# A change to a kernel

A Trainium2 kernel in raw Bass. Each change is traced through the code before it is run; then its result is given, and at the end why.

## The inputs

From the reference program:

~~~python
D_MODEL = 2048
BATCH = 1
SEQ = 128
DEPTH = 1
DEC_BATCH = 1
DEC_SEQ = 512
PAST_LEN = 256
GRID_W = 64
N_HEADS = 16
Q_LORA = 512
KV_LORA = 256
D_NOPE = 128
D_ROPE = 64
D_V = 128
ROPE_FREQS = D_ROPE // 4
ROPE_BASE = 10000.0
Q_BLOCK = 128
GM_WIDTH = 2048
GM_GROUPS = 8
GM_GC = GM_WIDTH // GM_GROUPS
CHUNK = 128
N_EXPERTS = 16
D_FF_EXPERT = D_MODEL // 2
EC_FACTOR = 2
IN_SPLITS = (Q_LORA, KV_LORA, D_ROPE, GM_WIDTH, GM_WIDTH, D_MODEL, D_MODEL)
IN_WIDTH = sum(IN_SPLITS)
EPS = 1e-6
kernel_name = "hybrid_mla_gmlp_ec_diffusion_step"
_drawn_inputs = setup_inputs
def setup_inputs(seed: int = 0) -> dict:
    key = jax.random.key(seed)
    ks = jax.random.split(key, 32)
    f = jnp.float32
    nrm = lambda k, shape, s: jax.random.normal(k, shape, f) * s
    L, D, H = DEPTH, D_MODEL, N_HEADS
    return {
        'x_prompt': nrm(ks[0], (BATCH, SEQ, D), 1.0),
        'x_sample': nrm(ks[1], (DEC_BATCH, DEC_SEQ, D), 1.0),
        'c': nrm(ks[2], (DEC_BATCH, D), 1.0),
        'cache_ckv': nrm(ks[3], (DEC_BATCH, L, PAST_LEN, KV_LORA), 1.0),
        'cache_krope': nrm(ks[4], (DEC_BATCH, L, PAST_LEN, D_ROPE), 1.0),
        'c_ctx': nrm(ks[5], (D,), 1.0),
        'g_attn': 1.0 + nrm(ks[6], (L, D), 0.02),
        'g_ffn': 1.0 + nrm(ks[7], (L, D), 0.02),
        'w_ada': nrm(ks[8], (L, D, 6 * D), 0.5 * D ** -0.5),
        'b_ada': nrm(ks[9], (L, 6 * D), 0.02),
        'w_in': nrm(ks[10], (L, D, IN_WIDTH), D ** -0.5),
        'g_qa': 1.0 + nrm(ks[11], (L, Q_LORA), 0.02),
        'w_qb': nrm(ks[12], (L, Q_LORA, H * (D_NOPE + D_ROPE)), Q_LORA ** -0.5),
        'g_kv': 1.0 + nrm(ks[13], (L, KV_LORA), 0.02),
        'w_uk': nrm(ks[14], (L, KV_LORA, H, D_NOPE), KV_LORA ** -0.5),
        'w_uv': nrm(ks[15], (L, KV_LORA, H, D_V), KV_LORA ** -0.5),
        'w_o_mla': nrm(ks[16], (L, H * D_V, D), (H * D_V) ** -0.5),
        'g_sgu': 1.0 + nrm(ks[17], (L, GM_WIDTH), 0.02),
        'w_s': nrm(ks[18], (L, GM_GROUPS, CHUNK, CHUNK), CHUNK ** -0.5),
        'b_s': 1.0 + nrm(ks[19], (L, GM_GROUPS, CHUNK), 0.02),
        'w_o_gm': nrm(ks[20], (L, GM_WIDTH, D), GM_WIDTH ** -0.5),
        'w_out': nrm(ks[21], (L, D, D), D ** -0.5),
        'w_router': nrm(ks[22], (L, D, N_EXPERTS), D ** -0.5),
        'w_e1': nrm(ks[23], (L, N_EXPERTS, D, D_FF_EXPERT), D ** -0.5),
        'w_e3': nrm(ks[24], (L, N_EXPERTS, D, D_FF_EXPERT), D ** -0.5),
        'w_e2': nrm(ks[25], (L, N_EXPERTS, D_FF_EXPERT, D), D_FF_EXPERT ** -0.5),
        'g_final': 1.0 + nrm(ks[26], (D,), 0.02),
    }
def setup_inputs(seed=0):
    import zlib
    import numpy as np
    out = dict(_drawn_inputs(seed))
    spreads = {}
    factors = {'cache_ckv': 8.0,
     'cache_krope': 8.0,
     'g_attn': 2.893,
     'g_ffn': 8.0,
     'g_qa': 8.0,
     'w_qb': 2.703,
     'g_kv': 2.708,
     'w_uk': 3.105,
     'g_sgu': 8.0,
     'b_s': 8.0,
     'g_final': 2.896}
    for name, (base, spread) in spreads.items():
        noise = np.random.default_rng([zlib.crc32(name.encode()), seed]).standard_normal(out[name].shape)
        drawn = base * np.exp(spread * noise) if base else spread * noise
        out[name] = __import__('jax').numpy.asarray(drawn.astype(out[name].dtype))
    for name, factor in factors.items():
        out[name] = (out[name] * factor).astype(out[name].dtype)
    return out
~~~

## The kernel

This version passes the check below. Parts that the changes do not touch are left out, as marked.

~~~python
from contextlib import ExitStack
import numpy as np
import concourse.bass as bass
from concourse import mybir
ALU = mybir.AluOpType
ACT = mybir.ActivationFunctionType
AX = mybir.AxisListType
F32 = mybir.dt.float32
F32R = mybir.dt.float32r
U32 = mybir.dt.uint32
P = 128
D = 2048
KT = D // P
N_CTX, N_LAT = 128, 512
N_TOK = N_CTX + N_LAT
TT = N_TOK // P
N_PAST = 256
Q_LORA, KV_LORA, D_ROPE = 512, 256, 64
# ... lines 19 to 22 left out
KVR = KV_LORA + D_ROPE
GROUPS, GC = 8, D // 8
EXPERTS, D_FF = 16, D // 2
CAP_LAT, CAP_CTX = 2 * N_LAT // EXPERTS, 2 * N_CTX // EXPERTS
SLOTS = CAP_LAT + CAP_CTX
NC = 512
# ... lines 29 to 40 left out
        self.landed = landed
        self.hi, self.split, self.used = sem(f"{name}_hi"), sem(f"{name}_split"), sem(f"{name}_used")
        self.n_stage, self.n_w = n_stage, n_w
class Map:
    def __init__(self, nc, at):
        self.nc, self.at = nc, at
    def new(self, name, shape, dtype):
        size = 4 * int(np.prod(shape[1:]))
        t = self.nc.alloc_sbuf_tensor_at(name, list(shape), dtype, offset=self.at)
        self.at += (size + 31) // 32 * 32
        assert self.at <= SBUF_TO, (name, self.at)
        return t
def phase_semaphores(ctx, nc, M):
    made = []
    ctx.callback(lambda: M.finished.append(made))
    def sem(name):
        made.append(nc.alloc_semaphore(name))
        return made[-1]
# ... lines 59 to 62 left out
def load_piece(sp, st, n, slot, dst, src):
    sp.wait_ge(st.split, n + 1)
    sp.dma_start(dst, src).then_inc(st.landed[slot], 16)
def piece_hi(act, st, n, slot, uses, dst, src):
    act.wait_ge(st.landed[slot], 16 * uses)
    act.wait_ge(st.used, n + 1)
    act.activation(dst, src, ACT.Copy).then_inc(st.hi, 1)
def piece_lo(dve, st, n, dst, src, hi):
    dve.wait_ge(st.hi, n + 1)
    dve.tensor_tensor(dst, src, hi.bitcast(F32), ALU.subtract).then_inc(st.split, 1)
# ... lines 73 to 76 left out
def pool_wait(pool, sem, value, passed):
    pool.wait_ge(sem, value)
    pool.sem_inc(passed, 1)
def x_tile(I, t):
    return I["x_prompt"][0] if t == 0 else I["x_sample"][0, bass.ts(t - 1, P), :]
def dense_piece(pe, st, n, g, wslot, W, x_hi, x_lo, acc, acc_ready, acc_free, evacuated, width=NC):
# ... lines 83 to 92 left out
    ins.then_inc(st.used, 1)
def wait_acc(engine, st, acc_ready, c, t):
    if t < TT - 1:
        engine.wait_ge(acc_ready, (TT - 1) * c + t + 1)
    else:
        engine.wait_ge(st.used, st.n_w + KG * c + KG)
A1 = 8
def phase_front(nc, M, I, W, O):
    m = Map(nc, M.phase_at)
    hT_at = m.at
    M.hT_hi = m.new("hT_hi", [P, KT, N_TOK], F32R)
    M.hT_lo = m.new("hT_lo", [P, KT, N_TOK], F32R)
    M.hT_end = m.at
    half = 4 * (KT // 2) * N_TOK
    raw = Map(nc, hT_at + half)
    x_row = [raw.new(f"x_row{b}", [P, D], F32) for b in range(2)]
    raw = Map(nc, hT_at + 3 * half)
# ... lines 110 to 115 left out
    M.qk_at = m.at
# ... lines 117 to 132 left out
    M.qaT_hi, M.qaT_lo = (m.new(f"qaT_{h}", [P, KG, N_TOK], F32R) for h in ("hi", "lo"))
    m.at = kr_at
    M.krT_hi, M.krT_lo = (m.new(f"krT_{h}", [P, N_KEY], F32R) for h in ("hi", "lo"))
# ... lines 136 to 141 left out
    m.at = kr_at + 2 * 4 * N_KEY
# ... lines 143 to 157 left out
    M.hw_raw = Map(nc, W.at).new("hw_raw", [P, 2, HW_ALL], F32)
    first = Map(nc, M.phase_at)
    M.ckvT = first.new("ckvT", [P, 2, N_KEY], F32)
    M.ckvT_hi, M.ckvT_lo = (first.new(f"ckvT_{h}", [P, 2, N_KEY], F32R) for h in ("hi", "lo"))
    M.hw_in, M.kv_full, M.kv_in = [M.pool_sem("hw_in0"), M.pool_sem("hw_in1")], M.pool_sem("kv_full_in"), M.pool_sem("kv_in")
# ... lines 163 to 170 left out
    with ExitStack() as ctx:
        sem = phase_semaphores(ctx, nc, M)
        ps = [ctx.enter_context(nc.psum_tensor(f"i_ps{b}", [P, NC], F32)) for b in range(8)]
# ... lines 174 to 182 left out
        x_mod, h_hi, h_lo = sem("x_mod"), sem("h_hi"), sem("h_lo")
# ... lines 184 to 192 left out
        M.front_stored = [(st_sem[t], 16 * n_stores(N_CH)) for t in range(TT)] + [(mod_out, 64 * BLOCKS)]
        q_sq, q_var, q_std, q_inv, q_hat, q_tr, q_hi, q_lo = (sem(f"q_{n}") for n in ("sq", "var", "std", "inv", "hat", "tr", "hi", "lo"))
        k_sq, k_var, k_std, k_inv, k_hat, k_tr, k_hi, k_lo = (sem(f"k_{n}") for n in ("sq", "var", "std", "inv", "hat", "tr", "hi", "lo"))
        rot_part, rot = sem("k_rot_part"), sem("k_rot")
        g_sq, g_sum, g_var, g_std, g_inv, g_hat, g_mm, g_mix, g_tr, g_ev = (
            sem(f"gm_{n}") for n in ("sq", "sum", "var", "std", "inv", "hat", "mm", "mix", "tr", "ev"))
# ... lines 199 to 208 left out
        def _(sp):
            def load_x(t):
                if t >= 3:
                    sp.wait_ge(x_tr, 4 * (t - 2))
                sp.dma_start(x_row[t % 3][:], x_tile(I, t)).then_inc(x_in[t % 3], 16)
            def load_ada(n):
                if n >= 4:
                    sp.wait_ge(a_used, n - 3)
                sp.dma_start(W.stage[:, n % 4, :], I["w_ada1"][n // A1, n % A1]).then_inc(a_in[n % 4], 16)
# ... lines 218 to 223 left out
            def load_ada2(n):
# ... lines 225 to 228 left out
                sp.dma_start(W.stage[:, n % 2, :], I["w_ada2"][n // KT, n % KT]).then_inc(b_landed[n % 2], 16)
# ... lines 230 to 261 left out
        def _(pool):
            pool.memset(M.ident[:], 0.0).then_inc(ident0, 1)
# ... lines 264 to 296 left out
            pool.wait_ge(h_lo, KT)
            pool.dma_start(bias2[:], I["b_ada2"][0]).then_inc(b_in, 16)
            for dst, src in ((g_q[:], I["g_qa"].to_broadcast((P, Q_LORA))), (g_kv[:], I["g_kv"].to_broadcast((P, KV_LORA))),
                             (table[:], I["rope_rows"].rearrange("(t p) n -> p t n", p=P))):
                pool.dma_start(dst, src).then_inc(consts, 16)
# ... lines 302 to 307 left out
            pool.dma_start(O["new_ckv"][0, 0], ev[:, 0, 0:KV_LORA]).then_inc(ctx_out, 16)
# ... lines 309 to 339 left out
            for dst, src in ((M.krT_hi, M.kvT_hi_d[:, 2, :]), (M.krT_lo, M.kvT_lo_d[:, 2, :])):
                pool.dma_start(dst[:], src).then_inc(back_in, 16)
            for dst, src in ((M.qaT_hi, M.qaT_hi_d), (M.qaT_lo, M.qaT_lo_d)):
                for t in range(TT):
                    pool.dma_start(dst[:, :, bass.ts(t, P)], src[t].rearrange("p (j n) -> p j n", j=KG)).then_inc(back_in, 16)
# ... lines 345 to 356 left out
        def _(act):
            def norm(t):
# ... lines 359 to 363 left out
                act.activation(st[:, 2, t:t + 1], st[:, 1, t:t + 1], ACT.Sqrt).then_inc(x_std, 1)
            def turned(t):
                for q in range(2):
                    act.wait_ge(x_tr, 4 * t + q + 1)
                    act.activation(xT[:, 4 * q:4 * q + 4, bass.ts(t, P)], ps[q][:].rearrange("p (j n) -> p j n", j=4),
                                   ACT.Copy).then_inc(ev_act, 1)
            def rows(g):
# ... lines 371 to 373 left out
                act.activation(mod_rows[:], ps[5 + g % 2][:, 0:2 * P], ACT.Copy).then_inc(a_rows, 1)
            def modulated(g):
                for k in range(KG * g, KG * g + KG):
                    act.wait_ge(x_mod, 2 * k + 2)
                    act.activation(M.hT_hi[:, k, :], xT[:, k, :], ACT.Copy).then_inc(h_hi, 1)
            def dense_hi(n):
# ... lines 380 to 382 left out
                act.activation(w_piece(W.hi, n), draw[n % 2][:, 0:KG * WIDTH[n // KG]], ACT.Copy).then_inc(d_hi, 1)
# ... lines 384 to 400 left out
            def q_turned():
                for t in range(TT):
# ... lines 403 to 405 left out
                    act.activation(stg[t % 2][0][:], ps[6 + t % 2][:], ACT.Copy).then_inc(q_hi, 1)
            def k_turned():
                for t in range(KEYT):
# ... lines 409 to 417 left out
                    act.activation(stg[b][0][:, 0:3 * P], ps[6 + b][:, 0:3 * P] if t < TT else past[:, t - TT, :], ACT.Copy).then_inc(k_hi, 1)
            def gm_turned(i):
                for t in range(TT):
# ... lines 421 to 424 left out
                    act.activation(gmT[:, t], ps[6 + n % 2][:].rearrange("p (j n) -> p j n", j=KG), ACT.Copy).then_inc(g_ev, 1)
            def root(var, std, stats):
                act.wait_ge(var, 1)
                act.activation(stats[:, 2, :], stats[:, 1, :], ACT.Sqrt).then_inc(std, 1)
# ... lines 429 to 432 left out
            act.activation(c_st[:, :, 0:2], csil[:].rearrange("p s t -> p t s"), ACT.Copy).then_inc(c_ok, 1)
# ... lines 434 to 462 left out
        def _(dve):
# ... lines 464 to 492 left out
            def modulated(g):
                for k in range(KG * g, KG * g + KG):
                    dve.wait_ge(h_hi, k + 1)
                    dve.tensor_tensor(M.hT_lo[:, k, :], xT[:, k, :], M.hT_hi[:, k, :].bitcast(F32), ALU.subtract).then_inc(h_lo, 1)
# ... lines 497 to 518 left out
            def squares(done, n, src, dst):
                if n:
                    dve.wait_ge(done, n)
                dve.scalar_tensor_tensor(junk[:, 0:src.shape[-1]], src, 1.0, src, ALU.mult, ALU.mult, accum_out=dst).then_inc(done, 1)
            def inverse(std, inv, stats):
                dve.wait_ge(std, 1)
                dve.reciprocal(stats[:, 3, :], stats[:, 2, :]).then_inc(inv, 1)
                dve.wait_ge(inv, 1)
# ... lines 527 to 540 left out
            def k_norm():
# ... lines 542 to 547 left out
                raw = ev[:, :, KV_LORA:KVR]
                dve.tensor_tensor(kr_cos[:], raw, table[:, :, 0:D_ROPE], ALU.mult).then_inc(rot_part, 1)
# ... lines 550 to 632 left out
        def _(pe):
# ... lines 634 to 660 left out
            def dense(c, g, t):
# ... lines 662 to 666 left out
                for j in range(KG):
                    k = KG * g + j
                    if c == 0 and t == 0:
                        pe.wait_ge(h_lo, k + 1)
# ... lines 671 to 676 left out
            def sum_rows(b):
                pe.wait_ge(b_acc, 2 * KT * (b + 1))
# ... lines 679 to 695 left out
            def k_turn(t):
# ... lines 697 to 704 left out
                pe.transpose(ps[6 + t % 2][:, 2 * P:3 * P], kr[:, t, :], M.ident[:]).then_inc(k_tr, 1)
# ... lines 706 to 776 left out
def phase_heads(nc, M, I, W):
    m = Map(nc, W.at + 4 * 2 * HW_ALL)
    raw = M.hw_raw
# ... lines 780 to 789 left out
    M.x_raw_at = M.phase_at + 4 * (2 * KT + KG) * N_TOK
    M.x_raw = Map(nc, M.x_raw_at).new("xT_raw", [P, 2, KG, N_TOK], F32)
    M.proj_w_in, M.proj_x_in = [M.pool_sem(f"proj_w_in{b}") for b in range(4)], [M.pool_sem(f"proj_x_in{b}") for b in range(2)]
# ... lines 793 to 804 left out
    with ExitStack() as ctx:
        sem = phase_semaphores(ctx, nc, M)
        pair = [ctx.enter_context(nc.psum_tensor(f"h_ps{b}", [P, 2, NC], F32)) for b in range(4)]
# ... lines 808 to 814 left out
        M.o_out = o_out
# ... lines 816 to 832 left out
        def cols(u):
            return slice(2 * (u % 2), 2 * (u % 2) + 1)
        @block.sync
        def _(sp):
# ... lines 837 to 842 left out
            for a in range(HEADS):
                if a + 3 < HEADS:
                    next_head(a + 3)
                if a == HEADS - 2:
                    sp.wait_ge(pv, HEADS)
                    for n in range(KG):
                        sp.dma_start(W.stage[:, n, :], I["w_o_gm"][0, n]).then_inc(M.proj_w_in[n], 16)
# ... lines 850 to 857 left out
        def _(act):
            def weights(n):
# ... lines 860 to 864 left out
                act.activation(part_hi[:, b, 0:split_width(n)], raw[:, b, 0:split_width(n)], ACT.Copy).then_inc(w_hi, 1)
            def evac_qn(n):
                act.wait_ge(pq, n + 1)
                act.activation(qn[n % 2][0][:].rearrange("p (c n) -> p c n", c=2), pair[0][:, :, 0:N_TOK // 2], ACT.Copy).then_inc(e_hi, 1)
            def evac_qr(n):
                act.wait_ge(rot_sum, 2 * (n // 2) + 2)
                act.activation(qr[n % 2][own(n), :], rot[n // 2 % 2][own(n), :], ACT.Copy).then_inc(e_hi, 1)
            def evac_kn(n):
                act.wait_ge(pk, n + 1)
                act.activation(kn[n % 2][0][:].rearrange("p (c n) -> p c n", c=2), pair[0][:, :, 0:N_KEY // 2], ACT.Copy).then_inc(e_hi, 1)
            def evac_v(n):
                act.wait_ge(pv, n + 1)
                act.activation(v[n % 2][0][:, 0:4, :], pair[1][:, 0, :].rearrange("p (t d) -> p t d", t=4), ACT.Copy)
                act.activation(v[n % 2][0][:, 4:KEYT, :], pair[1][:, 1, 0:(KEYT - 4) * P].rearrange("p (t d) -> p t d", d=P), ACT.Copy).then_inc(e_hi, 1)
            def exp(a, u):
# ... lines 880 to 882 left out
                act.activation(prob[u % 2][:].rearrange("p (c n) -> p c n", c=2), lat_scores(u), ACT.Exp, bias=red[:, 1, cols(u)],
                               scale=SM_SCALE, accum_out=red[:, 2, cols(u)]).then_inc(exp_ok, 1)
            def turn_hi(a, u):
# ... lines 886 to 893 left out
                act.activation(pT[a % 2][0][:, :, bass.ts(u, P)].rearrange("p (c k) q -> p c k q", c=2),
                               lat_scores(u).rearrange("p c (k q) -> p c k q", q=P), ACT.Copy).then_inc(pt_hi, 1)
            def evac_o(a):
# ... lines 897 to 900 left out
                act.activation(o_sb[a % 2][:, N_CTX:], pair[1][:, 0, :], ACT.Copy).then_inc(o_ev, 1)
# ... lines 902 to 933 left out
        def _(dve):
            lo = lambda out, src, hi: dve.tensor_tensor(out, src, hi.bitcast(F32), ALU.subtract)
            def weights(n):
# ... lines 937 to 939 left out
                lo(part_lo[:, b, w], raw[:, b, w], part_hi[:, b, w]).then_inc(w_lo, 1)
# ... lines 941 to 944 left out
            def rotate(j):
# ... lines 946 to 950 left out
                dst = rot[j // 2 % 2]
                dve.tensor_tensor(dst[:, toks], pair[1][:, j % 2, 0:N_TOK // 2], table[:, 0, toks], ALU.mult).then_inc(rot_part, 1)
# ... lines 953 to 956 left out
                dve.tensor_tensor(dst[:, toks], dst[:, toks], rot_sin[:], ALU.add).then_inc(rot_sum, 1)
# ... lines 958 to 969 left out
            def top(a, u):
# ... lines 971 to 974 left out
                dve.tensor_reduce(red[:, 0, cols(u)], lat_scores(u), AX.XY, ALU.max).then_inc(mx_ok, 1)
# ... lines 976 to 978 left out
            def divide(a, u):
# ... lines 980 to 985 left out
                dve.tensor_scalar(prob[u % 2][:], prob[u % 2][:], red[:, 3, cols(u)], None, ALU.mult).then_inc(p_ok, 1)
# ... lines 987 to 1141 left out
def phase_projects(nc, M, I, W):
# ... lines 1143 to 1156 left out
    M.shift_logit = m.new("shift_logit", [P, 2, EXPERTS], F32)
    M.squares = m.new("x_squares", [P, D // NC, TT], F32)
    M.logitT = m.new("logitT", [EXPERTS, N_TOK], F32)
# ... lines 1160 to 1167 left out
    M.xg = [[wide(first_xg[:, i, t, :]) for t in range(TT)] for i in range(2)]
    M.xg.append([wide(third_xg[:, t, :] if t < 4 else more[:, t, :]) for t in range(TT)])
    M.xg.append([by_j(last_xg, t) for t in range(TT)])
    N_CH = D // NC
    GM, MLA, OUT = range(3)
# ... lines 1173 to 1176 left out
    M.ew_landed = [M.pool_sem(f"ew_landed{n}") for n in range(8)]
    with ExitStack() as ctx:
        new = phase_semaphores(ctx, nc, M)
        sem = lambda n: new(f"proj_{n}")
        ps = [ctx.enter_context(nc.psum_tensor(f"p_ps{b}", [P, NC], F32)) for b in range(8)]
# ... lines 1182 to 1194 left out
        stage = lambda n: W.stage[:, n % 4, :]
# ... lines 1196 to 1208 left out
        def _(sp):
            def load_w(n):
                sp.wait_ge(w_split, n - 3)
                sp.dma_start(stage(n), WT[n // PER][(n % PER) // KG, n % KG]).then_inc(w_in[n % 4], 16)
            def load_x(s, g):
                if x_at(s, g) >= 2:
                    sp.wait_ge(x_l, x_at(s, g) - 1)
                if s == MLA and g == 0:
                    for b in range(2):
                        sp.wait_ge(M.o_out[b], 16 * (HEADS // 2))
                if s == OUT:
                    for b in range(2):
                        sp.wait_ge(turn_out[b], 16 * ((TT * (g + 1) + 1 - b) // 2))
                src = XT[s].rearrange("(g j p) n -> g p j n", g=KG, j=KG)[g]
                sp.dma_start(x_raw[:, g % 2], src).then_inc(x_in[g % 2], 16)
# ... lines 1224 to 1242 left out
            for q in range(4):
                sp.wait_ge(w_split, N_PIECES - 3 + q)
                sp.dma_start(W.stage[:, q, :], I["w_e1"][0, q]).then_inc(M.ew_landed[q], 16)
        @block.gpsimd
        def _(pool):
# ... lines 1248 to 1265 left out
            for c in range(3 * N_CH):
                s, i = c // N_CH, c % N_CH
                for t in range(TT):
# ... lines 1269 to 1274 left out
                    elif s != MLA:
                        dst = M.ma if s == GM else M.xn
                        pool.dma_start(tile(dst, t, i), side[:, t, :]).then_inc(stored[t], 16)
# ... lines 1278 to 1297 left out
        def _(act):
            def weights(n):
# ... lines 1300 to 1304 left out
                act.activation(W.hi[:, n % 2, :], stage(n), ACT.Copy).then_inc(w_h, 1)
            def x_part(s, g):
                act.wait_ge(x_in[g % 2], 16 * (x_at(s, g) // 2 + 1))
                wait_free_group(act, s, g)
                act.activation(x_hi[:, KG * g:KG * g + KG, :], x_raw[:, g % 2], ACT.Copy).then_inc(x_h, 1)
            def back(i):
                for t in range(TT):
# ... lines 1312 to 1315 left out
                    act.activation(turned[:, n % 2], ps[5 + n % 2][:].rearrange("p (j n) -> p j n", j=KG), ACT.Copy).then_inc(tr_ev, 1)
            def last_hi():
                wait_free_group(act, OUT, KG - 1)
                for t in range(TT):
                    n = TT * (N_CH - 1) + t
                    act.wait_ge(tr, n + 1)
                    act.activation(x_hi[:, KT - KG:KT, bass.ts(t, P)], ps[5 + n % 2][:].rearrange("p (j n) -> p j n", j=KG), ACT.Copy).then_inc(x_h, 1)
# ... lines 1323 to 1329 left out
            def xg_turned(i, t):
                n = TT * i + t
                act.wait_ge(xg_tr, n + 1)
                if i < N_CH - 1:
                    if n:
                        act.wait_ge(logit, n)
                    dst, src = wide(xg_T), ps[5]
                else:
                    dst, src = by_j(last_T, t), ps[t]
                act.activation(dst, wide(src[:]), ACT.Copy).then_inc(xg_ev, 1)
            weights(0)
            act.wait_ge(x_in[0], 16)
            for k in range(KG):
                act.activation(x_hi[:, k, :], x_raw[:, 0, k, :], ACT.Copy).then_inc(first_h, 1)
# ... lines 1344 to 1371 left out
        def _(dve):
            sub = lambda out, src, hi: dve.tensor_tensor(out, src, hi.bitcast(F32), ALU.subtract)
            def weights(n):
                dve.wait_ge(w_h, n + 1)
                sub(W.lo[:, n % 2, :], stage(n), W.hi[:, n % 2, :]).then_inc(w_split, 1)
# ... lines 1377 to 1379 left out
            def last_lo():
                for t in range(TT):
                    dve.wait_ge(x_h, 3 * KG - 2 + t + 1)
                    sub(x_lo[:, KT - KG:KT, bass.ts(t, P)], ps[5 + (TT * (N_CH - 1) + t) % 2][:].rearrange("p (j n) -> p j n", j=KG),
                        x_hi[:, KT - KG:KT, bass.ts(t, P)]).then_inc(x_l, 1)
# ... lines 1385 to 1388 left out
            def gained(i, t):
# ... lines 1390 to 1396 left out
                dve.tensor_tensor(M.xg[i][t], wide(side[:, t, :]), wide(gain[:, min(t, 1), :]), ALU.mult).then_inc(xg_ok, 1)
# ... lines 1398 to 1561 left out
def phase_experts(nc, M, I, W, O):
    PB, NP = 8, 24
    N0 = 2 * PB
    LEAD, NS, NW = 3, 8, 3
# ... lines 1566 to 1569 left out
    assert m.at <= M.phase_at + X_END
    m = Map(nc, M.phase_at)
    xg = m.new("xg", [SLOTS, D], F32)
    xT_hi, xT_lo = (m.new(f"xgT_{h}", [P, KT, SLOTS], F32R) for h in ("hi", "lo"))
    sil = m.new("silu_a", [SLOTS, D_FF], F32)
    hid = m.new("hidden", [SLOTS, D_FF], F32)
    HK = D_FF // P
    hT_hi, hT_lo = (m.new(f"hiddenT_{h}", [P, HK, SLOTS], F32R) for h in ("hi", "lo"))
    y = m.new("expert_y", [SLOTS, D], F32)
    assert m.at <= M.phase_at + X_END
    m = Map(nc, M.phase_at + X_END + X_END // 4)
    more_stage = [m.new(f"w_stage{n}", [P, PIECE], F32) for n in range(4, 7)]
    m = Map(nc, M.x_raw_at)
    gate2 = m.new("gate2", [SLOTS, D], F32)
    m = Map(nc, M.phase_at + 2 * X_END)
    more_stage.append(m.new("w_stage7", [P, PIECE], F32))
    m = Map(nc, M.phase_at + 2 * X_END + X_END // 4 * 3)
    gates = m.new("gates", [SLOTS, EXPERTS], F32)
    rows = m.new("rows", [SLOTS, EXPERTS], U32)
    cur_g = m.new("rows_gather", [SLOTS, 1], U32)
    cur_s = m.new("rows_scatter", [SLOTS, 1], U32)
    cur_gate = m.new("gate_now", [SLOTS, 1], F32)
    st = m.new("r_stats", [P, 4, TT], F32)
# ... lines 1593 to 1598 stand in the diff
    idx_f = m.new("r_idx_f", [EXPERTS, SLOTS], F32)
    assert m.at <= M.phase_at + 2 * X_END + X_END // 4 * 3 + 4 * 4 * NC
    rows_lat, rows_ctx = m.new("rows_lat", [CAP_LAT, 1], U32), m.new("rows_ctx", [CAP_CTX, 1], U32)
    fst, rst = m.new("f_stats", [P, 5, TT], F32), m.new("last_stats", [SLOTS, 5], F32)
    assert m.at <= M.phase_at + 2 * X_END + X_END // 4 * 3 + 6144
# ... lines 1604 to 1614 stand in the diff
        s = Stream(sem, "ew", NS, NW, M.ew_landed)
        gathered, scattered = M.pool_sem("gathered"), M.pool_sem("scattered")
        idx_g, idx_s, passed, y_free, gate_in = sem("idx_g"), sem("idx_s"), sem("e_passed"), sem("y_free"), sem("gate2_in")
        x_tr, x_hi, x_lo, sil_ok, hid_ok, h_tr, h_hi, h_lo, y_ev = (
            sem(f"e_{n}") for n in ("x_tr", "x_hi", "x_lo", "sil_ok", "hid_ok", "h_tr", "h_hi", "h_lo", "y_ev"))
        sum2, var, std, inv, scaled = (sem(f"r_{n}") for n in ("sum2", "var", "std", "inv", "scaled"))
        log_tr, log_ok, top, neg, ex, ex_inv, aff_ok, aff_tr, aff_ev, picked, picks, pick_tr, pick_ok = (
            sem(f"r_{n}") for n in ("log_tr", "log_ok", "top", "neg", "ex", "ex_inv", "aff_ok", "aff_tr", "aff_ev", "picked", "picks", "pick_tr", "pick_ok"))
        shift_in, h_ok, h_out = sem("r_shift_in"), sem("r_h_ok"), [M.pool_sem(f"r_h_out{b}") for b in range(3)]
# ... lines 1624 to 1630 stand in the diff
        E2 = I["w_e2"]
        @block.sync
        def _(sp):
            def load(n, slot, src):
                load_piece(sp, s, n, slot, stage(slot), src)
            def first(e, n, j0):
                for which in range(2):
                    for q in range(PB):
                        load(n + PB * which + q, (j0 + PB * which + q) % NS, E13[which][e, q])
            def last(e, n, j0):
                for c in range(2):
                    for q in range(PB // 2):
                        load(n + 4 * c + q, (j0 + 4 * c + q) % NS, E2[e, c, q])
            for r in range(2):
# ... lines 1645 to 1648 left out
            for a, b, r in ((0, CAP_LAT, 1), (CAP_LAT, SLOTS, 0)):
# ... lines 1650 to 1652 left out
            with sp.Fori(0, EXPERTS - 2) as i:
                first(i + 1, NP * i + N0, 0)
                last(i, NP * i + N0 + 2 * PB, 2 * PB)
            n0 = NP * (LAST - 1) + N0
# ... lines 1657 to 1664 left out
        def _(pool):
            pool.sem_inc(y_free, 1)
            pool.sem_inc(x_tr, 3)
            def gather(e):
                pool_wait(pool, x_tr, 3 * e + 3, passed)
                pool.tensor_copy(cur_g[:], rows[:, bass.ds(e, 1)]).then_inc(idx_g, 1)
                pool_wait(pool, idx_g, e + 1, passed)
                pool.indirect_dma_start(out=xg[:], out_offset=None, in_=M.h2,
                                        in_offset=bass.IndirectOffsetOnAxis(ap=cur_g[:, 0:1], axis=0)).then_inc(gathered, 16)
            def scatter(e):
                pool.tensor_copy(cur_s[:], rows[:, bass.ds(e, 1)]).then_inc(idx_s, 1)
                pool.tensor_copy(cur_gate[:], gates[:, bass.ds(e, 1)]).then_inc(idx_s, 1)
                pool_wait(pool, idx_s, 2 * e + 2, passed)
                pool_wait(pool, y_ev, 2 * e + 3, passed)
                pool.indirect_dma_start(out=M.xn, out_offset=bass.IndirectOffsetOnAxis(ap=cur_s[:, 0:1], axis=0),
                                        in_=y[:], in_offset=None, compute_op=ALU.add).then_inc(scattered, 16)
                pool_wait(pool, scattered, 16 * e + 16, y_free)
# ... lines 1682 to 1688 left out
                pool.wait_ge(h_out[b], 32 if b < 2 else 16)
            pool.wait_ge(pick_ok, 2)
            gather(0)
            gather(1)
            with pool.Fori(0, EXPERTS - 2) as i:
                gather(i + 2)
                scatter(i)
            scatter(LAST - 1)
            def load_x(t):
                for h in range(2):
                    pool.dma_start(f_x[t % N_F][h][:], M.xn[bass.ts(t, P), bass.ts(h, D // 2)]).then_inc(f_in[t % N_F], 16)
            pool.tensor_copy(cur_s[:], rows[:, LAST:LAST + 1]).then_inc(idx_s, 1)
            pool.tensor_copy(cur_gate[:], gates[:, LAST:LAST + 1]).then_inc(idx_s, 1)
            pool_wait(pool, idx_s, 2 * LAST + 2, passed)
# ... lines 1703 to 1725 stand in the diff
            return (xT_hi if hi else xT_lo)[:, a:b, :], pair[0][:, g % 2, 0:(b - a) * SLOTS].rearrange("p (k n) -> p k n", n=SLOTS)
        @block.scalar
        def _(act):
            def hi(n, j, i):
                slot = j % NS
                uses = j // NS + 1 if i is None else N0 // NS + NP // NS * i + j // NS + 1
                w = j % NW if i is None else (N0 + j) % NW
                piece_hi(act, s, n, slot, uses, W.hi[:, w, :], stage(slot))
            def rows_hi(e, g):
                act.wait_ge(x_tr, 3 * e + g + 4)
                dst, src = turned_rows(e, g, True)
                act.activation(dst, src, ACT.Copy).then_inc(x_hi, 1)
            def silu(e):
                act.wait_ge(s.used, NW + PB if isinstance(e, int) and e == 0 else NW + N0 + NP * (e - 1) + PB)
                act.activation(sil[:].rearrange("p (c n) -> p c n", c=2), pair[0][0:SLOTS, :, :], ACT.Silu).then_inc(sil_ok, 1)
            def hidden_hi(e):
                act.wait_ge(h_tr, e + 1)
                act.activation(hT_hi[:].rearrange("p (c k) n -> p c k n", c=2), pair[3][:, :, 0:HK // 2 * SLOTS].rearrange("p c (k n) -> p c k n", n=SLOTS),
                               ACT.Copy).then_inc(h_hi, 1)
            def body(i, rows=True):
                n0 = NP * i + N0
                for j in range(NP):
                    hi(n0 + j + LEAD, j + LEAD, i)
# ... lines 1749 to 1763 left out
            act.wait_ge(var, 1)
            act.activation(st[:, 2, :], st[:, 1, :], ACT.Sqrt).then_inc(std, 1)
            act.wait_ge(inv, 1)
# ... lines 1767 to 1786 left out
            def f_squares(t):
                act.wait_ge(f_in[t % N_F], 32 * (t // N_F + 1))
                for h in range(2):
                    if t + h:
                        act.wait_ge(f_sq, 2 * t + h)
                    else:
                        act.wait_ge(sil_ok, EXPERTS)
                    act.activation(pair[0][:], f_x[t % N_F][h][:].rearrange("p (c n) -> p c n", c=2), ACT.Square,
                                   accum_out=fst[:, h, t:t + 1]).then_inc(f_sq, 1)
            def f_root(t):
                act.wait_ge(f_var, t + 1)
                act.activation(fst[:, 3, t:t + 1], fst[:, 2, t:t + 1], ACT.Sqrt).then_inc(f_std, 1)
            def l_square(h):
                act.wait_ge(l_x, h + 1)
                if h:
                    act.wait_ge(l_sq, 1)
                else:
                    act.wait_ge(f_sq, 2 * TT)
                act.activation(pair[0][0:SLOTS], xg[:, bass.ts(h, D // 2)].rearrange("p (c n) -> p c n", c=2), ACT.Square,
# ... lines 1806 to 1827 stand in the diff
            dve.sem_inc(s.split, NS)
            sub = lambda out, src, part: dve.tensor_tensor(out, src, part.bitcast(F32), ALU.subtract)
            def lo(n, j, i):
                slot = j % NS
                w = j % NW if i is None else (N0 + j) % NW
                piece_lo(dve, s, n, W.lo[:, w, :], stage(slot), W.hi[:, w, :])
            def rows_lo(e, g):
                dve.wait_ge(x_hi, 3 * e + g + 1)
                dst, src = turned_rows(e, g, False)
                sub(dst, src, turned_rows(e, g, True)[0]).then_inc(x_lo, 1)
            def hidden(e):
                dve.wait_ge(s.used, NW + N0 if isinstance(e, int) and e == 0 else NW + N0 + NP * (e - 1) + 2 * PB)
                dve.wait_ge(sil_ok, e + 1)
                dve.tensor_tensor(hid[:].rearrange("p (c n) -> p c n", c=2), pair[1][0:SLOTS, :, :],
                                  sil[:].rearrange("p (c n) -> p c n", c=2), ALU.mult).then_inc(hid_ok, 1)
            def hidden_lo(e):
                dve.wait_ge(h_hi, e + 1)
                sub(hT_lo[:].rearrange("p (c k) n -> p c k n", c=2), pair[3][:, :, 0:HK // 2 * SLOTS].rearrange("p c (k n) -> p c k n", n=SLOTS),
                    hT_hi[:].rearrange("p (c k) n -> p c k n", c=2)).then_inc(h_lo, 1)
            def out(e, c, n_end):
                dve.wait_ge(s.used, NW + n_end)
                if c == 0:
                    dve.wait_ge(y_free, e + 1)
                    dve.wait_ge(idx_s, 2 * e + 2)
                half = lambda t: t[:, bass.ts(c, D // 2)].rearrange("p (c n) -> p c n", c=2)
                dve.scalar_tensor_tensor(half(y), pair[2 + c][0:SLOTS, :, :], cur_gate[:], half(gate2), ALU.mult, ALU.mult).then_inc(y_ev, 1)
            def body(i, rows=True):
                n0 = NP * i + N0
# ... lines 1856 to 1875 left out
            dve.tensor_scalar(st[:, 1, :], st[:, 0, :], 1.0 / D, EPS, ALU.mult, ALU.add).then_inc(var, 1)
            dve.wait_ge(std, 1)
            dve.reciprocal(st[:, 3, :], st[:, 2, :]).then_inc(inv, 1)
            dve.wait_ge(inv, 1)
# ... lines 1880 to 1909 left out
            dve.tensor_scalar(idx_f[:, 0:CAP_LAT], idx_f[:, 0:CAP_LAT], float(N_CTX), None, ALU.add).then_inc(picks, 1)
            dve.wait_ge(pick_tr, 1)
            dve.tensor_copy(rows[:], pair[3][0:SLOTS, 0, EXPERTS:2 * EXPERTS]).then_inc(pick_ok, 1)
            dve.tensor_copy(gates[:], pair[3][0:SLOTS, 0, 0:EXPERTS]).then_inc(pick_ok, 1)
            dve.tensor_scalar(rows_lat[:], pair[3][0:CAP_LAT, 0, 2 * EXPERTS - 1:2 * EXPERTS], -float(N_CTX), None, ALU.add).then_inc(rows_y_ok, 1)
            dve.tensor_copy(rows_ctx[:], pair[3][0:CAP_CTX, 0, 3 * EXPERTS - 1:3 * EXPERTS]).then_inc(rows_y_ok, 1)
# ... lines 1916 to 1927 left out
            def f_variance(t):
                dve.wait_ge(f_sq, 2 * t + 2)
                dve.tensor_tensor(fst[:, 2, t:t + 1], fst[:, 0, t:t + 1], fst[:, 1, t:t + 1], ALU.add).then_inc(f_sum, 1)
                dve.wait_ge(f_sum, t + 1)
                dve.tensor_scalar(fst[:, 2, t:t + 1], fst[:, 2, t:t + 1], 1.0 / D, EPS, ALU.mult, ALU.add).then_inc(f_var, 1)
            def f_normal(t):
                dve.wait_ge(f_std, t + 1)
                dve.reciprocal(fst[:, 4, t:t + 1], fst[:, 3, t:t + 1]).then_inc(f_inv, 1)
                dve.wait_ge(f_inv, t + 1)
                dve.wait_ge(g_in, 16)
                for h in range(2):
                    x = f_x[t % N_F][h][:]
                    dve.scalar_tensor_tensor(x, x, fst[:, 4, t:t + 1], g_final[:, bass.ts(h, D // 2)], ALU.mult, ALU.mult).then_inc(f_ok, 1)
            def l_add(h):
                dve.wait_ge(gathered, 16 * EXPERTS + 16)
                dve.wait_ge(y_ev, 2 * LAST + 2 + h)
                c = bass.ts(h, D // 2)
                dve.tensor_tensor(xg[:, c], xg[:, c], y[:, c], ALU.add).then_inc(l_x, 1)
            def last_hidden():
                dve.wait_ge(s.used, NW + n0 + 3 * PB)
                dve.wait_ge(sil_ok, EXPERTS)
                dve.tensor_tensor(hid[:].rearrange("p (c n) -> p c n", c=2), pair[1][0:SLOTS, :, :],
# ... lines 1950 to 1956 stand in the diff
                if j == 11:
# ... lines 1958 to 1976 stand in the diff
            dve.tensor_scalar(rst[:, 2:3], rst[:, 2:3], 1.0 / D, EPS, ALU.mult, ALU.add).then_inc(l_var, 1)
            dve.wait_ge(l_std, 1)
            dve.reciprocal(rst[:, 4:5], rst[:, 3:4]).then_inc(l_inv, 1)
            dve.wait_ge(l_inv, 1)
            for h in range(2):
                c = bass.ts(h, D // 2)
                dve.scalar_tensor_tensor(xg[:, c], xg[:, c], rst[:, 4:5], g_final[0:SLOTS, c], ALU.mult, ALU.mult).then_inc(l_ok, 1)
        @block.tensor
        def _(pe):
            pe.sem_inc(s.used, NW)
            pe.sem_inc(y_ev, 1)
            def turn_rows(e, g):
                if g == 0:
# ... lines 1990 to 1995 left out
                for k in range(a, b):
                    ins = pe.transpose(pair[0][:, g % 2, bass.ts(k - a, SLOTS)], xg[:, bass.ts(k, P)], M.ident[0:SLOTS, 0:SLOTS])
                ins.then_inc(x_tr, 1)
            def up(n, q, w, out):
                pe.wait_ge(s.split, n + 1 + NS)
                for j in range(2):
                    k = 2 * q + j
                    for c in range(2):
                        cols = slice(j * D_FF + c * NC, j * D_FF + (c + 1) * NC)
                        ins = product(pe, out[0:SLOTS, c, :], xT_hi[:, k, :], xT_lo[:, k, :], W.hi[:, w, cols], W.lo[:, w, cols], k == 0, k == KT - 1)
                ins.then_inc(s.used, 1)
            def turn_hidden(e):
                pe.wait_ge(hid_ok, e + 1)
                pe.wait_ge(y_ev, 2 * e + 1)
                for k in range(HK):
                    ins = pe.transpose(pair[3][:, k // (HK // 2), bass.ts(k % (HK // 2), SLOTS)], hid[:, bass.ts(k, P)], M.ident[0:SLOTS, 0:SLOTS])
                ins.then_inc(h_tr, 1)
            def down(e, n, c, q, w):
                if q == 0 and c == 0:
                    pe.wait_ge(h_lo, e + 1)
                pe.wait_ge(s.split, n + 1 + NS)
                for j in range(2):
                    k = 2 * q + j
# ... lines 2019 to 2024 stand in the diff
                pe.wait_ge(x_lo, 3 * i + 6)
                pe.wait_ge(sil_ok, i + 1)
                for q in range(PB):
                    up(n0 + q, q, (N0 + q) % NW, pair[0])
                turn_hidden(i)
                for q in range(PB):
                    up(n0 + PB + q, q, (N0 + PB + q) % NW, pair[1])
                for c in range(2):
                    for q in range(PB // 2):
                        j = 2 * PB + 4 * c + q
                        down(i, n0 + j, c, q, (N0 + j) % NW)
                        if j == 16 and rows:
                            turn_rows(i + 2, 0)
# ... lines 2038 to 2040 left out
            for t in range(TT):
                ins = pe.transpose(pair[1][:, 0, bass.ts(t, EXPERTS)], M.logitT[:, bass.ts(t, P)], M.ident[0:EXPERTS, 0:EXPERTS])
            ins.then_inc(log_tr, 1)
            for t in range(TT):
                pe.wait_ge(aff_ok, t + 1)
                out = pair[2][0:EXPERTS, 0, bass.ts(t - 1, P)] if t else pair[2][0:EXPERTS, 1, 0:P]
                pe.transpose(out, aff[:, t, :], M.ident[:]).then_inc(aff_tr, 1)
# ... lines 2048 to 2050 left out
            pe.transpose(pair[3][0:CAP_CTX, 0, 2 * EXPERTS:3 * EXPERTS], idx_f[:, CAP_LAT:SLOTS], M.ident[0:EXPERTS, 0:EXPERTS]).then_inc(pick_tr, 1)
# ... lines 2052 to 2054 left out
            for q in range(PB):
                up(q, q, q % NW, pair[0])
            for q in range(PB):
                up(PB + q, q, (PB + q) % NW, pair[1])
# ... lines 2059 to 2062 left out
            n0 = NP * (LAST - 1) + N0
            pe.wait_ge(x_lo, 3 * LAST + 3)
            pe.wait_ge(sil_ok, LAST)
            for q in range(PB):
                up(n0 + q, q, (N0 + q) % NW, pair[0])
                if q == 4:
                    turn_hidden(LAST - 1)
            for c in range(2):
                for q in range(PB // 2):
                    j = PB + 4 * c + q
                    down(LAST - 1, n0 + j, c, q, (N0 + j) % NW)
            for q in range(PB):
                j = 2 * PB + q
                up(n0 + j, q, (N0 + j) % NW, pair[1])
            turn_hidden(LAST)
# ... lines 2078 to 2084 stand in the diff
    inv = inv.astype(np.float32)
    return np.stack([(t // 64).astype(np.float32)[:, None] * inv, (t % 64).astype(np.float32)[:, None] * inv], 1)
def constants():
    a = rope_angles()
    cos = np.ones((N_TOK, 2, 2, ROPE_FREQS), np.float32)
    sin = np.zeros((N_TOK, 2, 2, ROPE_FREQS), np.float32)
    cos[N_CTX:] = np.cos(a)[:, :, None, :]
    sin[N_CTX:] = np.stack([-np.sin(a), np.sin(a)], 2)
    cos, sin = (t.transpose(0, 2, 1, 3).reshape(N_TOK, D_ROPE) for t in (cos, sin))
    turned = np.roll(sin.reshape(N_TOK, 2, D_ROPE // 2), 1, 1).reshape(N_TOK, D_ROPE)
    return {"rope_rows": np.concatenate([cos, sin], 1),
            "rope_cols": np.concatenate([cos, cos, turned, turned], 1).reshape(N_TOK, 2, P).transpose(2, 1, 0).reshape(P, 2 * N_TOK)}
def halves_first(a):
    return a.reshape(*a.shape[:-1], 2, 2, ROPE_FREQS).swapaxes(-2, -3).reshape(a.shape)
def build(nc, I, O, phases=99):
    outer = ExitStack()
    M, W = Names(), Names()
    M.finished = []
    M.pool_sem = lambda name: outer.enter_context(nc.semaphore(name))
    keep = Map(nc, SBUF_FROM)
    M.ident = keep.new("ident", [P, P], F32)
    M.c_st = keep.new("c_st", [P, KT, 32], F32)
    W.at = keep.at
    W.stage = keep.new("w_stage", [P, 4, PIECE], F32)
# ... lines 2109 to 2112 left out
    M.phase_at = keep.at
    dram = lambda name, shape: nc.dram_tensor(name, shape, F32, kind="Internal").ap()
    M.mod = dram("mod", [2, 6 * D])
    M.acts = dram("acts", [N_TOK, 4 * D])
    M.oaT = dram("oaT", [D, N_TOK])
    M.ma = dram("ma", [N_TOK, D])
    M.mT = dram("mT", [D, N_TOK])
    M.xn = dram("xn", [N_TOK, D])
    M.h2 = dram("h2", [N_TOK, D])
    M.obT = dram("obT", [D, N_TOK])
    rounded = lambda name, shape: nc.dram_tensor(name, shape, F32R, kind="Internal").ap()
    M.qaT_hi_d, M.qaT_lo_d = (rounded(f"qaT_{h}_d", [TT, P, KG * P]) for h in ("hi", "lo"))
    M.kvT_hi_d, M.kvT_lo_d = (rounded(f"kvT_{h}_d", [P, 3, N_KEY]) for h in ("hi", "lo"))
    M.ckvT_d = dram("ckvT_d", [P, 2, N_TOK])
# ... lines 2127 to 2145 left out
def front_inputs(c, c_ctx, g_attn, w_ada, b_ada):
# ... lines 2147 to 2153 left out
    cols = np.concatenate([cs, by_tile(b[0:D]), by_tile(b[D:2 * D]), by_tile(g)], 1)
# ... lines 2155 to 2170 left out
def kernel(**inputs):
# ... lines 2172 to 2174 left out
    arrays, I, O = {}, {}, {}
# ... lines 2176 to 2184 left out
    for name, a in {**rest, **constants(), **front_inputs(**front), **mix_inputs(**mix), **head_weights(**own)}.items():
        a = np.ascontiguousarray(laid_out(name, np.asarray(a)))
        arrays[f"in_{name}"] = a
        I[name] = nc.dram_tensor(f"in_{name}", a.shape, mybir.dt.from_np(a.dtype), kind="ExternalInput").ap()
    for name, shape in _OUTS.items():
        O[name] = nc.dram_tensor(f"out_{name}", shape, F32, kind="ExternalOutput").ap()
# ... lines 2191 to 2193 left out
~~~

## The check

Each version is built for the chip and then run in the instruction-level simulator with its race detector on. The run must end, and the outputs must be finite and agree with the reference within bounds. A version can fail by a data race, a semaphore race, a deadlock, NaN or inf, wrong values, a read of memory that it has not written, or a refusal by the build. The simulator fills memory that was never written with NaN and refuses most reads of bytes that still belong to an earlier tile.

## Change 1, to the kernel above

~~~diff
--- before.py
+++ after.py
@@ -1593,6 +1593,8 @@
     sm = m.new("r_softmax", [P, 4, TT], F32)
     logits = m.new("r_logits", [P, TT, EXPERTS], F32)
     aff = m.new("r_aff", [P, TT, EXPERTS], F32)
+    PLAIN = 3
+    hT_raw = Map(nc, m.at).new("hiddenT_raw", [P, HK, SLOTS], F32)
     affT = m.new("r_affT", [EXPERTS, N_TOK], F32)
     val = m.new("r_val", [EXPERTS, SLOTS], F32)
     idx = m.new("r_idx", [EXPERTS, SLOTS], U32)
@@ -1604,11 +1606,12 @@
     g_final = Map(nc, M.phase_at + 2 * X_END + X_END // 4 * 3 + 6144).new("g_final_rows", [P, D], F32)
     f_x = [[Map(nc, M.phase_at + at).new(f"f_x{b}{h}", [P, D // 2], F32) for h, at in enumerate(ats)] for b, ats in enumerate((
         (X_END, X_END + 2 * D), (2 * X_END + X_END // 4 + 4 * D, 2 * X_END + X_END // 4 + 6 * D), (2 * X_END + X_END // 4 + 8 * D, X_END + X_END // 4 + 3 * 4 * PIECE)))]
+    f_x.append([Map(nc, M.phase_at + 4 * D + h * 4 * KT * SLOTS).new(f"f_x3{h}", [P, D // 2], F32) for h in range(2)])
+    f_x.append([Map(nc, M.phase_at + 4 * D + 2 * 4 * KT * SLOTS + h * 4 * D_FF).new(f"f_x4{h}", [P, D // 2], F32) for h in range(2)])
     N_F = len(f_x)
     LAST = EXPERTS - 1
     stage = lambda slot: W.stage[:, slot, :] if slot < 4 else more_stage[slot - 4][:]
     TXG = ((0, 6), (6, 12), (12, 16))
-    F_AT = (23, 24, 25, 28, 30)
     with ExitStack() as ctx:
         sem = phase_semaphores(ctx, nc, M)
         pair = [ctx.enter_context(nc.psum_tensor(f"e_ps{b}", [P, 2, NC], F32)) for b in range(4)]
@@ -1624,7 +1627,7 @@
         f_in, f_out, g_in = [M.pool_sem(f"f_in{b}") for b in range(N_F)], [M.pool_sem(f"f_out{b}") for b in range(N_F)], sem("f_g_in")
         f_sq, f_sum, f_var, f_std, f_inv, f_ok, rows_y_ok, last_out = (
             *(sem(f"f_{n}") for n in ("sq", "sum", "var", "std", "inv", "ok", "rows")), M.pool_sem("last_out"))
-        l_x, l_sq, l_sum, l_var, l_std, l_inv, l_ok = (sem(f"last_{n}") for n in ("x", "sq", "sum", "var", "std", "inv", "ok"))
+        l_x, l_sq, l_sum, l_var, l_std, l_inv, l_ok, l_warm, l_raw = (sem(f"last_{n}") for n in ("x", "sq", "sum", "var", "std", "inv", "ok", "warm", "raw"))
         clear_finished(nc, M)
         block = ctx.enter_context(nc.Block())
         E13 = [I[n] for n in ("w_e1", "w_e3")]
@@ -1703,23 +1706,26 @@
             pool_wait(pool, x_tr, 3 * LAST + 6, passed)
             pool.indirect_dma_start(out=xg[:], out_offset=None, in_=M.xn,
                                     in_offset=bass.IndirectOffsetOnAxis(ap=cur_s[:, 0:1], axis=0)).then_inc(gathered, 16)
-            for t in range(N_F):
+            for t in range(TT):
+                if t == 3:
+                    pool_wait(pool, s.used, NW + NP * (LAST - 1) + N0 + 3 * PB, passed)
+                if t == 4:
+                    pool_wait(pool, h_tr, LAST + 1, passed)
                 load_x(t)
             for t in range(TT):
                 pool.wait_ge(f_ok, 2 * t + 2)
                 dst = O["y_prompt"][0] if t == 0 else O["y_sample"][0, bass.ts(t - 1, P), :]
                 for h in range(2):
-                    pool.dma_start(dst[:, bass.ts(h, D // 2)], f_x[t % N_F][h][:]).then_inc(f_out[t % N_F], 16)
-                if t + N_F < TT:
-                    pool.wait_ge(f_out[t % N_F], 32)
-                    load_x(t + N_F)
-            for b in range(N_F):
-                pool.wait_ge(f_out[b], 32 * len(range(b, TT, N_F)))
+                    pool.dma_start(dst[:, bass.ts(h, D // 2)], f_x[t][h][:]).then_inc(f_out[t], 16)
             pool.wait_ge(rows_y_ok, 2)
             pool.wait_ge(l_ok, 2)
-            for a, b, which, y_all in ((0, CAP_LAT, rows_lat, O["y_sample"][0]), (CAP_LAT, SLOTS, rows_ctx, O["y_prompt"][0])):
-                pool.indirect_dma_start(out=y_all, out_offset=bass.IndirectOffsetOnAxis(ap=which[:, 0:1], axis=0),
-                                        in_=xg[a:b, :], in_offset=None).then_inc(last_out, 16)
+            pool.wait_ge(f_out[0], 32)
+            pool.indirect_dma_start(out=O["y_prompt"][0], out_offset=bass.IndirectOffsetOnAxis(ap=rows_ctx[:, 0:1], axis=0),
+                                    in_=xg[CAP_LAT:SLOTS, :], in_offset=None).then_inc(last_out, 16)
+            for t in range(1, TT):
+                pool.wait_ge(f_out[t], 32)
+            pool.indirect_dma_start(out=O["y_sample"][0], out_offset=bass.IndirectOffsetOnAxis(ap=rows_lat[:, 0:1], axis=0),
+                                    in_=xg[0:CAP_LAT, :], in_offset=None).then_inc(last_out, 16)
             pool.wait_ge(last_out, 32)
         def turned_rows(e, g, hi):
             a, b = TXG[g]
@@ -1806,22 +1812,27 @@
                                accum_out=rst[:, h:h + 1]).then_inc(l_sq, 1)
             n0 = NP * (LAST - 1) + N0
             for j in range(4 * PB):
-                if j + LEAD < 4 * PB:
+                if j + LEAD < 4 * PB - PLAIN:
                     hi(n0 + j + LEAD, j + LEAD, LAST - 1)
                 if j == 5:
                     hidden_hi(LAST - 1)
                 if j == 7:
                     silu(LAST)
+                if j == 8:
+                    act.activation(rst[:, 3:4], M.ident[0:SLOTS, 0:1], ACT.Sqrt).then_inc(l_warm, 1)
                 if j == 23:
                     hidden_hi(LAST)
-                for t, at in enumerate(F_AT):
-                    if j == at:
-                        f_squares(t)
-                    if j == at + 1:
-                        f_root(t)
+                    act.activation(hT_raw[:].rearrange("p (c k) n -> p c k n", c=2), pair[3][:, :, 0:HK // 2 * SLOTS].rearrange("p c (k n) -> p c k n", n=SLOTS),
+                                   ACT.Copy).then_inc(l_raw, 1)
+            f_squares(0)
+            for t in range(TT):
+                f_root(t)
+                if t + 1 < TT:
+                    f_squares(t + 1)
             l_square(0)
             l_square(1)
             act.wait_ge(l_var, 1)
+            act.wait_ge(l_warm, 1)
             act.activation(rst[:, 3:4], rst[:, 2:3], ACT.Sqrt).then_inc(l_std, 1)
         @block.vector
         def _(dve):
@@ -1950,7 +1961,9 @@
                                   sil[:].rearrange("p (c n) -> p c n", c=2), ALU.mult).then_inc(hid_ok, 1)
             n0 = NP * (LAST - 1) + N0
             for j in range(4 * PB):
-                if j + LEAD < 4 * PB:
+                if j == 22:
+                    last_hidden()
+                if j + LEAD < 4 * PB - PLAIN:
                     lo(n0 + j + LEAD, j + LEAD, LAST - 1)
                 if j == 5:
                     hidden_lo(LAST - 1)
@@ -1958,19 +1971,21 @@
                     out(LAST - 1, 0, n0 + PB + 4)
                 if j == 15:
                     out(LAST - 1, 1, n0 + 2 * PB)
-                if j == 23:
-                    last_hidden()
+                if j == 22:
                     hidden_lo(LAST)
-                if j == 27:
-                    out(LAST, 0, n0 + 3 * PB + 4)
-                    l_add(0)
-                for t, at in enumerate(F_AT):
-                    if j == at:
-                        f_variance(t)
-                    if j == at + 1:
-                        f_normal(t)
+            f_variance(0)
+            out(LAST, 0, n0 + 3 * PB + 4)
+            l_add(0)
+            f_normal(0)
+            f_variance(1)
+            f_normal(1)
+            f_variance(2)
             out(LAST, 1, n0 + 4 * PB)
             l_add(1)
+            for t in range(2, TT):
+                f_normal(t)
+                if t + 1 < TT:
+                    f_variance(t + 1)
             dve.wait_ge(l_sq, 2)
             dve.tensor_tensor(rst[:, 2:3], rst[:, 0:1], rst[:, 1:2], ALU.add).then_inc(l_sum, 1)
             dve.wait_ge(l_sum, 1)
@@ -2019,6 +2034,15 @@
                     for cc in range(2):
                         cols = slice(j * D // 2 + cc * NC, j * D // 2 + (cc + 1) * NC)
                         ins = product(pe, pair[2 + c][0:SLOTS, cc, :], hT_hi[:, k, :], hT_lo[:, k, :], W.hi[:, w, cols], W.lo[:, w, cols], k == 0, k == HK - 1)
+                ins.then_inc(s.used, 1)
+            def down_plain(c, q, j):
+                pe.wait_ge(l_raw, 1)
+                pe.wait_ge(s.landed[j % NS], 16 * (N0 // NS + NP // NS * (LAST - 1) + j // NS + 1))
+                for jj in range(2):
+                    k = 2 * q + jj
+                    for cc in range(2):
+                        cols = slice(jj * D // 2 + cc * NC, jj * D // 2 + (cc + 1) * NC)
+                        ins = pe.matmul(pair[2 + c][0:SLOTS, cc, :], hT_raw[:, k, :], stage(j % NS)[:, cols], start=(k == 0), stop=(k == HK - 1))
                 ins.then_inc(s.used, 1)
             def body(i, rows=True):
                 n0 = NP * i + N0
@@ -2078,7 +2102,10 @@
             for c in range(2):
                 for q in range(PB // 2):
                     j = 3 * PB + 4 * c + q
-                    down(LAST, n0 + j, c, q, (N0 + j) % NW)
+                    if j < 4 * PB - PLAIN:
+                        down(LAST, n0 + j, c, q, (N0 + j) % NW)
+                    else:
+                        down_plain(c, q, j)
 def rope_angles():
     t = np.arange(N_LAT)
     inv = 1.0 / (10000.0 ** (np.arange(ROPE_FREQS, dtype=np.float32) / ROPE_FREQS))
~~~

### Trace

1. Hunks in order.
- H1: adds `PLAIN = 3` and `hT_raw` [128, 8, 80] F32 at `m.at`, without advancing `m`.
- H2: adds `f_x[3]`, `f_x[4]`, so `N_F` = 5; removes `F_AT`.
- H3: adds semaphores `l_warm`, `l_raw`.
- H4 (pool): five loads of `f_x`, with waits on `s.used` and `h_tr`; the reload loop goes; the two last scatters wait on `f_out` separately.
- H5 (act): last three `hi` dropped; warm Sqrt into `rst[:, 3:4]`; copy `pair[3]` to `hT_raw`; `f_squares` and `f_root` move behind the loop.
- H6, H7 (dve): last three `lo` dropped; `last_hidden` and `hidden_lo(LAST)` move to j = 22; `f_variance`, `f_normal`, `out`, `l_add` move behind the loop.
- H8, H9 (pe): `down_plain` for j = 29, 30, 31, plain F32 matmuls from `hT_raw` and `stage`.

2. Numbers. SLOTS = 64 + 16 = 80, HK = 8, LAST = 15, n0 = 24·14 + 16 = 352. `s.used` starts at NW = 3, so piece n complete means `s.used` = n + 4. PE order at the end: up j 0..7 into `pair[0]`, down(14) j 8..15, up j 16..23 into `pair[1]`, `turn_hidden(15)`, down j 24..31.

3. `hT_raw` placement. It takes 4·8·80 = 2560 bytes. `affT` is [16, 640], also 2560 bytes, so the overlay is exact. Can the write hit a live `affT`? The act copy follows `act.wait_ge(h_tr, e + 1)` with e = 15. The picks made from `affT` precede `pick_ok`, which gates `gather(0)` and thereby every expert. The old use is over, and PE reads `hT_raw` only after `pe.wait_ge(l_raw, 1)`.

4. `f_x[3]` placement. `xg` takes 8192 = 4·D bytes; `xT_hi` spans 8192 to 13312, `xT_lo` 13312 to 18432. `f_x3h` starts at 8192 + h·5120 and takes 4096 bytes: inside `xT_hi` and `xT_lo`. Their last readers are the up pieces j 16..23. Piece j = 23 is n = 375, complete at `s.used` = 379. The pool waits for 3 + 336 + 16 + 24 = 379. The count matches.

5. `f_x[4]` placement. It starts at 8192 + 10240 = 18432, which is `sil`, and 22528, which is `hid`, 4096 bytes each. `hid` is last read by `turn_hidden(15)`, which brings `h_tr` to 16, the value waited for. `sil` is last read by `last_hidden`, whose `hid_ok` = 16 gates that transpose. `silu(LAST)` precedes it through `sil_ok`. Both overlays are covered by the one wait.

6. Pool counts. Each `f_in[t]` receives 32, and `f_squares` waits `32 * (t // N_F + 1)` = 32 for t = 0..4. Each `f_out[t]` receives 32. The `y_prompt` scatter waits `f_out[0]`, the `y_sample` scatter waits `f_out[1..4]`, so each follows the plain stores to its own tensor. The loads read `M.xn` after `scatter(LAST - 1)`, which ends in a wait on `scattered`.

7. Dropped pieces. `j + 3 < 29` gives j ≤ 25, last split piece 28. `s.split` ends at 8 + 381 = 389. `down` for piece 28 waits 380 + 1 + 8 = 389. The load of piece 31 (n = 383) waits `split` ≥ 384. Printed waits are met; the sync tail, lines 1657 to 1664, is left out. `down_plain` waits `landed[5..7]` for 16·(2 + 42 + 3 + 1) = 768, the same formula as `hi`, and 384 pieces over 8 slots give 48 loads each. The removed `lo` waits guarded `W.hi` and `W.lo`, which these pieces no longer use.

8. Deadlock at j = 22 on DVE? `last_hidden` waits `s.used` ≥ 379, which needs `lo` of piece 23, issued at j = 20. `lo` of piece 25 then needs `hi` of 25, issued at act j = 22, which waits `used` ≥ 378. `hidden_lo(15)` waits `h_hi` = 16, from act j = 23 after `hi` of piece 26; that waits `used` ≥ 379. All reachable, so no cycle forms here.

9. Tail interleave. DVE: `f_variance(0)` needs `f_sq` 2; `out(15, 0)` needs `used` ≥ 3 + 352 + 28 = 383, piece 27; `out(15, 1)` needs 387, piece 31, and `down_plain` still increments `s.used`. Every `lo` and `hi` is already issued. Act alternates `f_root(t)` and `f_squares(t + 1)`; `f_variance(t)` always comes before `f_normal(t)`. `f_squares(4)` needs load 4, whose last wait is the one on `h_tr`. `l_square(0)` follows `f_root(4)`, and `f_variance(4)` needs nothing from it. The chain ends.

10. Accumulation in `pair[3]` for c = 1. `down` q = 0 covers k = 0, 1 with the start at k = 0; `down_plain` covers k = 2..7 with `start` false and `stop` at k = 7. The group is continuous, one bank per cc. Both new operands are F32 in SBUF, with 128 contraction partitions; the `stage` one has 512 columns. The body of `product` is left out.

11. New PSUM read of `pair[3]` on act, against DVE. In the passing code `hidden_lo` waits `h_hi`, so the act read ends before the DVE read starts. Now act issues `hidden_hi(LAST)`, which increments `h_hi` to 16, and directly afterwards a second copy from `pair[3][:, :, 0:320]`. DVE, at j = 22, waits `dve.wait_ge(h_hi, e + 1)` and then reads the same `pair[3][:, :, 0:320]`. Does any line hold either one? DVE never waits `l_raw`, and the act copy waits on nothing. The subtract is released by the end of the `hidden_hi` activation, the copy comes next on the act queue, and the two read the same two banks in all four quadrants. The Trainium skill, "PSUM — Partial Sum Buffer", states that two engines on one bank and quadrant at once raise a collision, a ScalarE read against a VectorE read included, with wrong data for the readers. The pair is unordered on every schedule.

12. The same read against PE. Piece j = 28 is `down(15, 380, 1, 0, ...)`, and it writes `pair[3][0:SLOTS]` with a start. It has no `l_raw` wait; that wait first appears at j = 29. Is there an indirect order? It waits `s.split` ≥ 389, from `lo` of piece 28, which waits `s.hi` ≥ 381, from `hi` of piece 28 at act j = 25. That activation is later on the act queue than the copy at j = 23, and the same page gives the ScalarE queue as strict FIFO. The write is thus released by a later act instruction; this reads as ordered, though only indirectly.

13. Warm Sqrt. It reads `M.ident[0:80, 0:1]`, values 1 and 0, written in the first phase, so the result is finite. The later write to `rst[:, 3:4]` waits `l_warm`. `l_square` writes columns 0 and 1 only. `rst` has no earlier user in the printed lines.

14. `pair[0]` as a scratch target. `f_squares(0)` waits `sil_ok` = 16, after the last up into `pair[0]`; later ones chain on `f_sq`. PE does not write `pair[0]` again.

15. Weighing. Counts, overlays and waits close in steps 3 to 10 and 12 to 14. The fault left is step 11: the `hT_raw` copy on act and `hidden_lo(LAST)` on DVE read the same banks of `pair[3]` with no semaphore between them. It comes late in the run, and no earlier fault was found. The uncertainty is whether the detector counts two reads as a bank conflict. The forecast is a PSUM bank conflict, reported as a data race.

Verdict before the run: it fails with a data race (chance of passing: 24 in 100).

### Result

The version failed with a data race.

~~~text
PsumBankConflict: PSUM bank conflict (core 0): DVE READ(e_ps3) and the earlier Activation READ(e_ps3) both use PSUM bank 6, partitions 0-31, and nothing orders them: the earlier instruction is Activation instruction #1141 and engine DVE is only synchronized with Activation instructions through #1140.
Prior Instruction I-17599 : ACT Activation out=[dt.float32@hiddenT_raw_16788_set:[[640, 128], [1, 640]]] in=[dt.float32@e_ps3_set:[[1024, 128], [512, 2], [1, 320]], 0, 1, 0] func=ActivationFunctionType.Copy  update:S[last_raw]++1
Current Instruction I-18003 : DVE TensorTensor wait:S[e_h_hi]>=16 out=[dt.float32r@hiddenT_lo_16772_set:[[640, 128], [1, 640]]] in=[dt.float32@e_ps3_set:[[1024, 128], [512, 2], [1, 320]], dt.float32@hiddenT_hi_16771_set:[[640, 128], [1, 640]]] op=AluOpType.subtract  update:S[e_h_lo]++1
~~~

## Trying a fix

Step 11 found this fault: the Activation copy into `hiddenT_raw`, with update `last_raw`, and the DVE subtract of `hidden_lo(LAST)`, held only by `e_h_hi` >= 16, both read bank 6 of `e_ps3`. The repair must hold the subtract until `l_raw` reaches 1.

~~~diff
--- before.py
+++ after.py
@@ -1973,4 +1973,5 @@
                     out(LAST - 1, 1, n0 + 2 * PB)
                 if j == 22:
+                    dve.wait_ge(l_raw, 1)
                     hidden_lo(LAST)
             f_variance(0)
~~~

The copy's own increment now releases the subtract, so the two reads of `pair[3]` cannot overlap. Since `down` for the last expert waits `h_lo`, the later PE write is also ordered behind the copy. The copy follows `hidden_hi(LAST)` at once and waits on nothing from DVE beyond what that call needed, so no cycle is added. The remaining risk is a fault hidden later in the tail, in the left-out lines or in the unsplit F32 products. Chance of passing: 86 in 100.

The patched version passed the check.

The run confirms that the wait on `l_raw` orders the two reads and that the tail completes with values inside the bounds; the patched version was not run on a chip. It cures the fault and leaves the change whole. The try's "must" is too strict: the reverse order, with the copy held until `h_lo` reaches 16, would also separate the two reads. The wait also puts the copy ahead of `h_lo` = 16, so TensorE's pieces 24 to 27, which use only `pair[2]`, can no longer overlap it. No run tested the placement of `hT_raw` or `down_plain` alone.

## Why change 1 failed

The Trainium skill, "PSUM — Partial Sum Buffer", gives the deciding rule: ScalarE and VectorE may not use one bank and quadrant at once, read against read included. Before the change, `hidden_hi` was ScalarE's one printed read of these banks for this step, and the `h_hi` wait kept `hidden_lo` behind it. By that page a chip would raise `PSUM_COLLISION` when the two overlap.

The trace in hindsight. Step 11 decided it. The first result settles the doubt of step 15: the detector counts two reads by different engines as a bank conflict. It does not settle step 12, whose order in the failing version rests on queue order and on waits for a later act instruction's increment, not the copy's own, before piece 28 writes `pair[3]`. In the patched version `h_lo` carries the copy's completion to TensorE, so the passing run does not test step 12's argument either. Step 3 rested on left-out lines between `affT` and `pick_ok`, step 7 on the left-out sync tail, step 10 on the left-out `product`.

To carry over. When a change adds a second read of a PSUM tile behind the instruction whose increment releases another engine's read of it, check that a wait separates the new read from that other read. Two reads of one bank and quadrant by ScalarE and VectorE need an order just as a write does.
